# A change to a kernel

A Trainium2 kernel in raw Bass. Each change is traced through the code before it is run; then its result is given, and at the end why.

## The inputs

From the reference program:

~~~python
D_MODEL = 1024
BATCH = 1
SEQ = 256
DEPTH = 2
GRID_W = 64
CTX_LEN = 256
N_MIXERS = 2
D_FF = 4 * D_MODEL
N_MOD = 6
NORM_EPS = 1e-6
MLA_HEADS = 8
MLA_NOPE = 128
MLA_ROPE = 64
MLA_V = 128
MLA_Q_RANK = 384
MLA_KV_RANK = 256
ROPE_BASE = 10000.0
Q_BLOCK = 128
GLA_HEADS = 4
GLA_DK = D_MODEL // 2 // GLA_HEADS
GLA_DV = D_MODEL // GLA_HEADS
GLA_GATE_RANK = 16
GLA_TAU = 16.0
GLA_CHUNK = 64
D_FF_2 = 4 * D_MODEL
CONV_W = 3
ML_HEADS = 8
ML_DV = D_MODEL // ML_HEADS
ML_DQK = ML_DV // 2
ML_QK_COLS = 2 * ML_HEADS * ML_DQK
ML_QKV_COLS = ML_QK_COLS + ML_HEADS * ML_DV
ML_PROJ_COLS = ML_QKV_COLS + ML_HEADS * ML_DV
ML_CHUNK = 128
EPS = 1e-6
N_CONV_LAYERS = (DEPTH + N_MIXERS - 1) // N_MIXERS
N_MLSTM_LAYERS = DEPTH // N_MIXERS
_drawn_inputs = setup_inputs
def setup_inputs(seed=0):
    out = dict(first_inputs(seed))
    for name, value in second_inputs(seed + 1).items():
        if name != "x":
            out[name + "_2"] = value
    return out
def setup_inputs(seed=0):
    import zlib
    import numpy as np
    out = dict(_drawn_inputs(seed))
    spreads = {}
    factors = {'mla_g_q': 8.0,
     'mla_g_kv': 3.829,
     'gla_g_o': 46.477,
     'ml_norm_w_2': 50.682,
     'gla_b_gate': 3.088}
    for name, (base, spread) in spreads.items():
        noise = np.random.default_rng([zlib.crc32(name.encode()), seed]).standard_normal(out[name].shape)
        drawn = base * np.exp(spread * noise) if base else spread * noise
        out[name] = jnp.asarray(drawn.astype(out[name].dtype))
    for name, factor in factors.items():
        out[name] = (out[name] * factor).astype(out[name].dtype)
    return out
~~~

## The kernel

This version passes the check below. Parts that the changes do not touch are left out, as marked.

~~~python
import math
from contextlib import ExitStack
import numpy as np
import concourse.bass as bass
from concourse import mybir
F32 = mybir.dt.float32
F32R = mybir.dt.float32r
BF16 = mybir.dt.bfloat16
I32 = mybir.dt.int32
ALU = mybir.AluOpType
ACT = mybir.ActivationFunctionType
AX = mybir.AxisListType
# ... lines 13 to 22 left out
    at = [0]
# ... lines 24 to 56 left out
    half = 32
# ... lines 58 to 67 left out
class Table:
# ... lines 69 to 71 left out
    def put(self, key, mark):
        if self.counting:
            assert key not in self.value, key
            self.value[key] = mark
        assert self.value[key] == mark, key
    def __call__(self, *key):
        if self.counting and key not in self.value:
            return None, 0
        return self.value[key]
class Signal:
    def __init__(self, sem, at):
        self.sem, self.at, self.n = sem, at, 0
    def up(self, *key, by=1):
        self.n += by
        if key:
            self.at.put(key, (self.sem, self.n))
        return self.sem, by
    def last(self):
        return self.sem, self.n
# ... lines 91 to 99 left out
        self.banks, self.key, self.b, self.n = banks, key, b, n
# ... lines 101 to 105 left out
    def filled(self, part=0):
        return self.banks.full[self.b].up("full", part, *self.key)
    def full(self, part=0):
# ... lines 109 to 115 left out
        self.aps, self.full, self.empty, self.at = aps, full, empty, at
# ... lines 117 to 121 left out
    def take(self, *key):
        b = self.queue.pop(0)
        n = self.uses[b]
        self.uses[b] += 1
        if self.at.counting:
            assert key not in self.place, key
            self.place[key] = (b, n)
        assert self.place[key] == (b, n)
        return BankUse(self, key, b, n)
    def give(self, *uses):
        for u in uses:
            self.queue.append(u.b)
    def of(self, *key):
        b, n = self.place.get(key, (0, 0)) if self.at.counting else self.place[key]
        return BankUse(self, key, b, n)
class Ring:
    def __init__(self, bufs, at):
        self.bufs, self.at = bufs, at
# ... lines 140 to 144 left out
    def take(self, *key):
        i = self.n % len(self.bufs)
        self.n += 1
        self.place[key] = i
        self.order.append(key)
        return self.bufs[i]
# ... lines 151 to 156 left out
    def of(self, *key):
        return self.bufs[self.place.get(key, 0) if self.at.counting else self.place[key]]
    def free_after(self, key, event):
        self.freed[key] = event
class Tally:
    def then_inc(self, sem, by=1):
        return self
    def wait_ge(self, sem, value):
        return self
    def dma_start(self, *a, **k):
        return self
# ... lines 168 to 197 left out
    for li, part in ADA_ORDER:
# ... lines 199 to 215 left out
class Walk:
    def __init__(self, n_blocks, split, unit, close):
        self.n_blocks, self.split, self.unit, self.close = n_blocks, split, unit, close
        self.at = self.cut = 0
# ... lines 220 to 225 left out
        key, unit, end = self.units.pop(0)
# ... lines 227 to 238 left out
    def enter(self, li, which):
        self.rate = RATE[li][which]
        a, e = self.at, self.at + LENGTH[li][which]
        first, last = {(0, 0): (range(a + 5, a + 11), 4), (1, 0): (range(a + 1, a + 5), 16),
# ... lines 243 to 245 left out
        if self.at in self.quiet:
# ... lines 247 to 258 left out
    def ensure(self, *keys):
        for key in keys:
            self.open.add(key)
            while key not in self.done:
                if any(u[0] == key for u in self.units):
                    assert self.units[0][0] in self.open
                    self.step()
                else:
                    self.flush(9)
    def cut_next(self, pool=False):
        if self.cut < self.n_blocks:
            self.split(self.cut, pool)
            self.cut += 1
    def take(self):
        n = self.at
        while self.cut < min(n + NSPL, self.n_blocks):
            self.cut_next(self.low_by_pool)
        self.at += 1
        self.pump()
        return n
# ... lines 279 to 301 left out
        for kk in range(0, D, 256):
# ... lines 303 to 335 left out
class Kern:
    def __init__(self, nc, A, out, ctx):
        self.A, self.out = A, out
        self.at = at = Table()
        self.ctx, self.nc = ctx, nc
        self.signals = []
        def sig(name):
            self.signals.append(Signal(ctx.enter_context(nc.semaphore(name)), at))
            return self.signals[-1]
        def sem(name):
            return ctx.enter_context(nc.semaphore(name))
        aps = [ctx.enter_context(nc.psum_tensor(f"bank{i}", [128, 512], F32)) for i in range(8)]
# ... lines 348 to 354 stand in the diff
        self.rows_in = sig("rows_in")
        self.mla_in, self.gla_in, self.gla_in2 = sig("mla_consts_in"), sig("gla_consts_in"), sig("gla_gate_in")
        self.conv_in, self.ml_in, self.ml_in2 = sig("conv_taps_in"), sig("mlstm_consts_in"), sig("mlstm_norm_in")
        self.out_done = sig("out_done")
        self.w_hi, self.w_lo, self.w_lo_pool, self.w_used = sig("w_hi"), sig("w_lo"), sig("w_lo_pool"), sig("w_used")
        self.silu, self.direct_used = sig("silu"), sig("direct_used")
        self.ada_sum, self.bias_cols, self.mod_done, self.gate_rows = sig("ada_sum"), sig("bias_cols"), sig("mod_done"), sig("gate_rows")
        self.mean_in, self.rstd_in = sig("mean_in"), sig("rstd_in")
        self.sq_sum, self.row_made, self.hidden = sig("sq_sum"), sig("row_made"), sig("hidden")
        self.y_gated, self.x_dve = sig("y_gated"), sig("x_dve")
        self.u_hi, self.u_sq, self.u_lo = sig("u_hi"), sig("u_sq"), sig("u_lo")
        self.act_own, self.dve_own, self.pool_own = sig("act_own"), sig("dve_own"), sig("pool_own")
        self.cq_scaled, self.cq_hi, self.o_hi, self.roped = sig("cq_scaled"), sig("cq_hi"), sig("o_hi"), sig("roped")
        self.score_max, self.p_exp, self.p_scaled = sig("score_max"), sig("p_exp"), sig("p_scaled")
        self.log_act, self.gate, self.decay, self.k_end = sig("log_act"), sig("gate"), sig("decay"), sig("k_end")
        self.qk_scaled, self.state, self.att = sig("qk_scaled"), sig("state"), sig("att")
# ... lines 371 to 377 left out
    def lay_out(self):
        nc, ctx, at = self.nc, self.ctx, self.at
        def sb(name, shape, dt=F32, stack=ctx):
            return stack.enter_context(nc.sbuf_tensor(name, shape, dt))
        self.X = sb("X", [128, 4, D])
# ... lines 383 to 422 left out
        for li in range(4):
# ... lines 424 to 492 left out
        self.at.counting = False
# ... lines 494 to 503 left out
LAYERS = [
# ... lines 505 to 513 left out
NEXT = {(li, 2): (li, 1, LAYERS[li]["both"]) for li in range(4)}
NEXT.update({(li, 5): (li + 1, 0, True) for li in range(3)})
NEXT[3, 5] = None
def layer_tiles(li):
    return [0, 1, 2, 3] if LAYERS[li]["both"] else [2, 3]
def pe_program(pe, k):
    w, ps, at = Waits(pe), k.banks, k.at
    HHL = (k.HH, k.HL)
# ... lines 522 to 539 left out
    def close(c):
# ... lines 541 to 549 left out
        elif c[0] == "finish":
# ... lines 551 to 560 left out
            else:
                b = ps.take("mod", li, part, ch)
                w.wait_ge(*b.before())
                for i, ty in enumerate(types):
                    for m in range(4):
                        p = mm(b[:, i * 4 + m:i * 4 + m + 1], k.acc[:, n % 2, ty, m * 128:m * 128 + 128], k.ones[:, 0:1])
                p.then_inc(*b.filled())
# ... lines 568 to 577 stand in the diff
                    kk, c = kp * 2 + j, j * 256 + (t % 2) * 128
                    p = pe.transpose(b[:, c:c + 128], k.Y4[:, t, kk * 128:kk * 128 + 128], k.ident[:])
                if t % 2:
                    p.then_inc(*b.filled())
        return bs
    def hidden_ready(li, which):
        made = (0, 1) if which == 0 or LAYERS[li]["both"] else (1,)
        def ready(kt):
            for hf in made:
                w.wait_ge(*at("hidden", li, which, hf, kt // 2))
        return ready
    def proj_feat(key, nblocks, c0, c1, ready, first=0):
        for nb in range(first, first + nblocks):
            bs = [ps.take(*key, nb * 2), ps.take(*key, nb * 2 + 1)]
            for kk in range(2):
                n = walk.take()
                wh, wl = block_ready(n)
                for m in range(2):
                    w.wait_ge(*bs[m].before())
# ... lines 597 to 601 left out
                    if kk == 1:
                        p.then_inc(*bs[m].filled())
# ... lines 604 to 608 left out
    def proj_feat_halves(key, li, which, rest):
        slots = walk.take4(False)
        bs = [ps.take(*key, n) for n in range(4)]
        for hf in range(2):
            c = hf * 256
            for nb in range(2):
                for kk in range(2):
# ... lines 616 to 619 left out
                    for m in range(2):
                        b = bs[nb * 2 + m]
                        w.wait_ge(*b.before())
                        for q in range(4):
                            kt = kk * 4 + q
                            w.wait_ge(*at("hidden", li, which, hf, kt // 2))
# ... lines 626 to 636 left out
    def proj_tok_halves(key, tiles, li, which, rest):
        slots = walk.take4(False)
        bs = {t: ps.take(*key, 0, t) for t in tiles}
        for hf in range(len(tiles) // 2):
            for kk in range(4):
# ... lines 642 to 644 left out
                for t in (hf * 2, hf * 2 + 1):
                    w.wait_ge(*bs[t].before())
                    for q in range(2):
                        kt = kk * 2 + q
                        w.wait_ge(*at("hidden", li, which, hf, kk))
                        p = mm3(bs[t][:, :], (k.HH[:, kt, t * 128:t * 128 + 128], k.HL[:, kt, t * 128:t * 128 + 128]),
                                (wh[:, q, :], wl[:, q, :]), kt == 0, kt == 7)
                    if kk == 3:
                        p.then_inc(*bs[t].filled())
# ... lines 654 to 659 left out
    def proj_tok(key, src, tiles, ready, nhs=(0, 1), width=512, off=0, among={}):
        H1, H2 = src
        for nh in nhs:
            bs = {t: ps.take(*key, nh, t) for t in tiles}
            for kk in range(4):
                if kk in among:
                    among[kk]()
                n = walk.take()
                wh, wl = block_ready(n)
                for t in tiles:
                    w.wait_ge(*bs[t].before())
                    o = (t - off) * 128
                    for q in range(2):
                        kt = kk * 2 + q
                        ready(kt)
                        p = mm3(bs[t][:, 0:width], (H1[:, kt, o:o + 128], H2[:, kt, o:o + 128]),
                                (wh[:, q, 0:width], wl[:, q, 0:width]), kt == 0, kt == 7)
                    if kk == 3:
                        p.then_inc(*bs[t].filled())
                if kk == 3:
                    block_used_with(n, bs[tiles[-1]])
                else:
                    p.then_inc(*k.w_used.up("w used", n))
            ps.give(*[bs[t] for t in tiles])
    def gate_proj(key, ready):
# ... lines 685 to 688 left out
        for q in range(8):
            ready(q)
# ... lines 691 to 695 left out
    def proj_last(key, src, tiles, ready, off, among={}):
        H1, H2 = src
        li, part = key[1:]
        proj_tok(key, src, tiles, ready, nhs=(0,), off=off, among=among)
        walk.ensure((li, part))
        if part == 5:
# ... lines 702 to 716 stand in the diff
                    ready(kt)
                    p = mm3(b[:, :], (H1[:, kt, o:o + 128], H2[:, kt, o:o + 128]), (wh[:, q, :], wl[:, q, :]), kt == 0, kt == 7)
                if kk == 3:
                    p.then_inc(*b.filled())
# ... lines 721 to 724 left out
    def transition(li, part, allowed):
        key, nxt = ("y", li, part), NEXT[li, part]
# ... lines 727 to 729 left out
        nli, which, both = nxt
# ... lines 731 to 733 left out
    def rest(ahead=None):
        while pending:
            key, nli, which, both, allowed = pending.pop()
# ... lines 737 to 740 left out
    def mlp(li):
        tiles = layer_tiles(li)
        c0, N = tiles[0] * 128, len(tiles) * 128
        UH, UL = k.U[li]
        ready = hidden_ready(li, 1)
        if N == 256:
            rest()
        for q in range(4):
            if q == 0 and N == 512:
                proj_feat_halves(("u", li, q), li, 1, rest)
                proj_feat(("u", li, q), 2, c0, c0 + N, ready, first=2)
            else:
                proj_feat(("u", li, q), 4, c0, c0 + N, ready)
            def u_ready(kt, q=q):
                w.wait_ge(*at("u lo", li, q, kt))
            if q < 3:
# ... lines 757 to 770 stand in the diff
            w.wait_ge(*b.before())
            for t in range(4):
                if f == 5:
                    w.wait_ge(*ps.of("ckv", 0, t).is_empty())
                else:
                    w.wait_ge(*at("cq scaled", 0 if f < 3 else 1, t))
# ... lines 777 to 779 left out
        def rope(key, x, x_in):
            b = ps.take("rope", key)
            w.wait_ge(*b.before())
            w.wait_ge(*x_in)
# ... lines 784 to 885 left out
    def gla():
        ready = hidden_ready(1, 0)
# ... lines 888 to 901 left out
        w.wait_ge(*at("gla consts"))
# ... lines 903 to 943 left out
        for r in range(2):
            for hp in range(2):
                b = ps.take("gs0", r, hp)
                w.wait_ge(*b.before())
                w.wait_ge(*at("k end ctx", 1, 1))
# ... lines 949 to 959 left out
        for n, (r, i, t) in enumerate(SCAN):
# ... lines 961 to 972 left out
            for h in range(4):
                w.wait_ge(*OB[t][h // 2].before())
                first = (t, h // 2) not in started
# ... lines 976 to 1001 left out
        w.wait_ge(*at("gla gain"))
# ... lines 1003 to 1021 left out
        def o_ready(kt):
            w.wait_ge(*at("gla o lo", kt // 2))
        proj_last(("y", 1, 2), (k.gOH, k.gOL), [2, 3], o_ready, 2)
    def conv():
        ready = hidden_ready(2, 0)
        def rest_and_taps():
# ... lines 1028 to 1030 left out
            w.wait_ge(*at("conv taps"))
# ... lines 1032 to 1040 left out
        def o_ready(kt):
            w.wait_ge(*at("conv lo", kt))
        proj_last(("y", 2, 2), (k.BH, k.BL), [0, 1, 2, 3], o_ready, 0)
    def mlstm():
        ready = hidden_ready(3, 0)
# ... lines 1046 to 1077 left out
        def state(r, g2):
# ... lines 1079 to 1081 left out
            w.wait_ge(*at("mlstm set"))
# ... lines 1083 to 1100 left out
        w.wait_ge(*at("mlstm norm"))
# ... lines 1102 to 1107 left out
        def front(h, r):
# ... lines 1109 to 1120 left out
            w.wait_ge(*at("mlstm consts"))
# ... lines 1122 to 1208 left out
        def o_ready(kt):
            w.wait_ge(*at("mlstm o lo", kt // 2))
# ... lines 1211 to 1218 left out
    def direct(ch, part, among):
# ... lines 1220 to 1222 left out
        for kk in range(4):
# ... lines 1224 to 1233 left out
        at.put(("direct used", j), b.full())
# ... lines 1235 to 1240 left out
            p = pe.transpose(b[:, m * 2:m * 2 + 2], k.drow[ch][part][:, m * 128:m * 128 + 128], k.ident[0:2, 0:2])
        p.then_inc(*b.filled())
        ps.give(b)
    direct(0, 0, lambda: None)
# ... lines 1245 to 1256 stand in the diff
        transition(li, 2, [(li, 5)])
        walk.enter(li, 1)
        walk.allow(*AHEAD[li])
        if li == 1:
            walk.ensure((2, 0), (2, 1))
            rest(lambda: make(2, 0, 0))
        mlp(li)
        transition(li, 5, [(li + 1, 2)])
def act_program(act, k):
    w, ps, at = Waits(act), k.banks, k.at
# ... lines 1267 to 1277 left out
    walk = Walk(len(k.blocks), split, unit, close)
# ... lines 1279 to 1286 left out
    def prep(li, which, t, x):
        for half in range(2):
            w.wait_ge(*x[half])
            sum_of_squares(k.X[:, t, half * 512:half * 512 + 512], k.xsq[:, t, half:half + 1], k.sq_sum)
        at.put(("x sq", li, which, t), k.sq_sum.last())
    def make(li, which, hf, kps=range(4)):
        pi = 2 * which
        for kp in kps:
            b = ps.of("h", li, which, hf, kp)
            t1 = k.ta.take("h", li, which, hf, kp)
            w.wait_ge(*b.full())
            w.wait_ge(*k.ta.before())
            for part in (pi + which, pi + which + 1):
                w.wait_ge(*(at("mod", li, part) if li + which else at("mod half", kp // 2, part)))
            for j in range(2):
                kk = kp * 2 + j
                a = act.activation(t1[:, j * 256:j * 256 + 256], b[:, j * 256:j * 256 + 256], ACT.Identity,
                                   scale=k.mod[:, li % 2, pi + 1, hf, kk:kk + 1], bias=k.mod[:, li % 2, pi, hf, kk:kk + 1])
            a.then_inc(*b.emptied())
    def proj_feat(nblocks, out, first=0):
        for nb in range(first, first + nblocks):
            walk.take()
            walk.take()
            out(nb * 2)
            out(nb * 2 + 1)
    def proj_feat_halves(out, rest):
        walk.take4(False)
# ... lines 1314 to 1324 stand in the diff
            out(0, t)
    def proj_tok(tiles, out, nhs=(0, 1), among={}):
        for nh in nhs:
            for kk in range(4):
                if kk in among:
                    among[kk]()
                walk.take()
            if 4 in among:
                among[4]()
            for t in tiles:
                out(nh, t)
    def proj_last(li, part, tiles):
        proj_tok(tiles, y_out(li, part), nhs=(0,))
        walk.ensure((li, part))
# ... lines 1339 to 1341 left out
    def y_out(li, part):
        def out(nh, t):
# ... lines 1344 to 1347 left out
            at.put(("y sq", li, part, nh, t), k.sq_sum.last())
        return out
    pending = []
    def tile_done(li, part, t):
        y_out(li, part)(1, t)
        if NEXT[li, part] is not None:
            prep(NEXT[li, part][0], NEXT[li, part][1], t, [at("x", li, part, t, half) for half in range(2)])
    def transition(li, part, allowed):
        nxt = NEXT[li, part]
        if len(layer_tiles(li)) == 4:
            nli, which, both = nxt
            tile_done(li, part, 0)
            tile_done(li, part, 1)
# ... lines 1361 to 1379 stand in the diff
            nli, which, both = nxt
            y_out(li, part)(1, 2)
        else:
            tile_done(li, part, 2)
# ... lines 1384 to 1386 left out
        prep(nli, which, 2, [at("x", li, part, 2, half) for half in range(2)])
        walk.ensure((nli, 3 * which), (nli, 3 * which + 1))
# ... lines 1389 to 1391 left out
        prep(nli, which, 3, [at("x", li, part, 3, half) for half in range(2)])
# ... lines 1393 to 1400 left out
        tiles = layer_tiles(li)
# ... lines 1402 to 1436 left out
    def mla():
# ... lines 1438 to 1450 left out
        def turned(f):
# ... lines 1452 to 1454 left out
            act.activation(oh, b[:, :], ACT.Copy, scale=k.gcol[:, f:f + 1]).then_inc(*k.cq_hi.up("cq hi", f))
# ... lines 1456 to 1514 left out
    def gla():
# ... lines 1516 to 1546 left out
        proj_tok([0, 1, 2, 3], v_out, nhs=(0,))
        log_gates((0, 1))
        proj_tok([0, 1, 2, 3], v_out, nhs=(1,))
# ... lines 1550 to 1556 left out
        proj_feat(1, q_out, first=1)
        def decays(n):
# ... lines 1559 to 1562 left out
            if n == 0:
                w.wait_ge(*at("k end ctx", 1, 1))
# ... lines 1565 to 1607 left out
        def gated(fp):
            w.wait_ge(*at("gla z", fp))
            act.activation(k.gOH[:, fp * 2:fp * 2 + 2, :], k.gzt[fp % 2][:, :].rearrange("p (k n) -> p k n", k=2),
                           ACT.Copy).then_inc(*k.o_hi2.up("gla o hi", fp))
        walk.low_by_pool = True
# ... lines 1613 to 1619 left out
        walk.low_by_pool = False
        proj_last(1, 2, [2, 3])
    def conv():
        def c_out(n):
# ... lines 1624 to 1627 left out
            if g:
                w.wait_ge(*at("conv lo", n - 2))
            act.activation(k.cv[i][:], b[:, :], ACT.Copy).then_inc(*b.emptied())
        def b_out(n):
            w.wait_ge(*at("conv gated", n))
            act.activation(k.BH[:, n, :], k.cv[n % 2][:], ACT.Copy).then_inc(*k.conv_hi.up("conv hi", n))
# ... lines 1634 to 1643 left out
    def mlstm():
# ... lines 1645 to 1687 left out
        proj_tok([0, 1, 2, 3], v_out, nhs=(0,), among={2: gates, 4: lambda: rows(0)})
        proj_feat(1, q_out)
        rows(1)
        proj_tok([0, 1, 2, 3], v_out, nhs=(1,), among={4: lambda: state(0, 0)})
        state(1, 0)
        proj_feat(1, q_out, first=1)
# ... lines 1694 to 1726 left out
        def gated_high(fp):
            w.wait_ge(*at("mlstm z", fp))
            act.activation(k.mOH[:, fp * 2:fp * 2 + 2, :], k.mzt[fp % 2][:, :].rearrange("p (k n) -> p k n", k=2),
                           ACT.Copy).then_inc(*k.o_hi2.up("mlstm o hi", fp))
        walk.low_by_pool = True
# ... lines 1732 to 1752 left out
        walk.low_by_pool = False
        proj_last(3, 2, [2, 3])
    b = ps.of("silu")
    w.wait_ge(*b.full())
    act.activation(k.silu_t[:, 0:32], b[:, 0:32], ACT.Exp, scale=-1.0).then_inc(*own.up("silu exp"))
    def direct_out(ch, part):
        b = ps.of("direct", ch, part)
# ... lines 1760 to 1774 stand in the diff
    walk.allow((0, 3), (0, 4), (0, 2))
    mixers = (mla, gla, conv, mlstm)
    for li in range(4):
        walk.enter(li, 0)
        mixers[li]()
# ... lines 1780 to 1782 left out
        if li == 1:
            walk.ensure((2, 0), (2, 1))
            rest()
            make(2, 0, 0)
        mlp(li)
        transition(li, 5, [(li + 1, 2)])
def dve_program(dve, k):
    w, ps, at = Waits(dve), k.banks, k.at
# ... lines 1791 to 1803 left out
        li, part, ch, kk, types = u[1:]
# ... lines 1805 to 1844 left out
        return k.mod_done.last() if part in (1, 4) else b.is_empty()
# ... lines 1846 to 1868 left out
    walk = Walk(len(k.blocks), split, unit, close)
    def mean(dst, parts, *key):
        dve.tensor_scalar(dst, parts[:, 0:1], parts[:, 1:2], D * EPS, ALU.add, ALU.add).then_inc(*k.mean_in.up("mean", *key))
    def prep(li, which, t):
        w.wait_ge(*at("x sq", li, which, t))
        mean(k.st[:, t, 2:3], k.xsq[:, t, :], "x", li, which, t)
        w.wait_ge(*at("rstd", "x", li, which, t))
        for half in range(2):
            c = half * 512
            dve.tensor_scalar(k.Y4[:, t, c:c + 512], k.X[:, t, c:c + 512], k.st[:, t, 3:4], 32.0, ALU.mult,
                              ALU.mult).then_inc(*k.row_made.up("row", li, which, t, half))
    def make(li, which, hf, kps=range(4)):
        for kp in kps:
            b = ps.of("h", li, which, hf, kp)
            t3 = k.ta.of("h", li, which, hf, kp)[:, :].rearrange("p (k n) -> p k n", k=2)
            oh = k.HH[:, kp * 2:kp * 2 + 2, hf * 256:hf * 256 + 256]
            ol = k.HL[:, kp * 2:kp * 2 + 2, hf * 256:hf * 256 + 256]
            w.wait_ge(*b.is_empty())
            dve.tensor_copy(oh, t3).then_inc(*own.up())
            w.wait_ge(*own.last())
            dve.tensor_tensor(ol, t3, oh.bitcast(F32), ALU.subtract).then_inc(*k.hidden.up("hidden", li, which, hf, kp))
            k.ta.free_after(("h", li, which, hf, kp), ("hidden", li, which, hf, kp))
    def residual(li, part, t):
        for nh in range(2):
            w.wait_ge(*at("y sq", li, part, nh, t))
        mean(k.st[:, t, 0:1], k.ysq[:, t, :], "y", li, part, t)
        gated_out(li, part, 1, t)
        w.wait_ge(*at("rstd", "y", li, part, t))
        for half in range(2):
            w.wait_ge(*at("gated", li, part, half, t))
            x = k.X[:, t, half * 512:half * 512 + 512]
            dve.scalar_tensor_tensor(out=x, in0=k.Y4[:, t, half * 512:half * 512 + 512], scalar=k.st[:, t, 1:2], in1=x,
                                     op0=ALU.mult, op1=ALU.add).then_inc(*k.x_dve.up("x", li, part, t, half))
    def proj_feat(nblocks, out, first=0):
        for nb in range(first, first + nblocks):
            walk.take()
            walk.take()
            out(nb * 2)
            out(nb * 2 + 1)
    def proj_feat_halves(out, rest):
        walk.take4(False)
# ... lines 1910 to 1920 stand in the diff
            out(0, t)
    def proj_tok(tiles, out, nhs=(0, 1), among={}):
        for nh in nhs:
            for kk in range(4):
                if kk in among:
                    among[kk]()
                walk.take()
            if 4 in among:
                among[4]()
            for t in tiles:
                out(nh, t)
    def proj_last(li, part, tiles):
        proj_tok(tiles, y_out(li, part), nhs=(0,))
        walk.ensure((li, part))
# ... lines 1935 to 1970 left out
    def tile_done(li, part, t):
        y_out(li, part)(1, t)
        residual(li, part, t)
        if NEXT[li, part] is not None:
            prep(NEXT[li, part][0], NEXT[li, part][1], t)
    def transition(li, part, allowed):
        nxt = NEXT[li, part]
        if len(layer_tiles(li)) == 4:
            nli, which, both = nxt
            tile_done(li, part, 0)
            tile_done(li, part, 1)
# ... lines 1982 to 2002 stand in the diff
            nli, which, both = nxt
            y_out(li, part)(1, 2)
        else:
            tile_done(li, part, 2)
            tile_done(li, part, 3)
            return
        residual(li, part, 2)
        walk.cut_next()
        prep(nli, which, 2)
        walk.ensure((nli, 3 * which), (nli, 3 * which + 1))
        y_out(li, part)(1, 3)
        walk.cut_next()
        residual(li, part, 3)
        walk.cut_next()
        prep(nli, which, 3)
# ... lines 2018 to 2025 left out
        tiles = layer_tiles(li)
# ... lines 2027 to 2046 left out
    def mla():
# ... lines 2048 to 2053 left out
        def mean_square(j, n):
            w.wait_ge(*at("cq sq", j))
            dve.tensor_scalar(k.st_cq[:, j, 1, :], k.st_cq[:, j, 0, :], 1.0 / n, EPS, ALU.mult,
                              ALU.add).then_inc(*k.mean_in.up("mean", "cq", j))
        def normed(j, c0, n):
            w.wait_ge(*at("rstd", "cq", j))
            for t in range(4):
                dve.tensor_scalar(k.CQ[:, t, c0:c0 + n], k.CQ[:, t, c0:c0 + n], k.st_cq[:, j, 2, t:t + 1], None,
                                  ALU.mult).then_inc(*k.cq_scaled.up("cq scaled", j, t))
        def turned(f):
# ... lines 2064 to 2067 left out
            else:
                oh, ol = (k.CQH[:, f, :], k.CQL[:, f, :]) if f < 3 else (k.CKH[:, f - 3, :], k.CKL[:, f - 3, :])
                w.wait_ge(*at("cq hi", f))
                dve.scalar_tensor_tensor(out=ol, in0=b[:, :], scalar=k.gcol[:, f:f + 1], in1=oh.bitcast(F32), op0=ALU.mult,
                                         op1=ALU.subtract).then_inc(*b.emptied())
        proj_tok([0, 1, 2, 3], nothing, nhs=(0,))
        mean_square(0, 384)
        normed(0, 0, 384)
        proj_tok([0, 1, 2, 3], nothing, nhs=(0,))
# ... lines 2077 to 2080 left out
        def rope(key, x):
            b = ps.of("rope", key)
            w.wait_ge(*b.full())
            w.wait_ge(*at("mla consts"))
# ... lines 2085 to 2105 left out
        def scores(h):
            i = h % 2
            parts = [(half, nk, P, t) for half, nk, P in ((1, 512, k.Pl), (0, 256, k.Pc)) for t in range(2)]
            for half, nk, P, t in parts:
# ... lines 2110 to 2112 left out
                dve.reduce_max(st[:, 0:1], b[:, 0:nk], AX.X).then_inc(*own.up())
# ... lines 2114 to 2152 left out
    def gla():
# ... lines 2154 to 2178 left out
        proj_tok([0, 1, 2, 3], v_out, nhs=(0,))
# ... lines 2180 to 2182 left out
        proj_tok([0, 1, 2, 3], v_out, nhs=(1,))
        for r in range(2):
            for t in range(2):
                w.wait_ge(*ps.of("gke", r, t).is_empty())
                w.wait_ge(*ps.of("gk", 0, t).is_empty())
                dve.tensor_tensor(k.gKE[:, r, t, :], k.gKE[:, r, t, :], k.gKC[:, t, :],
                                  ALU.mult).then_inc(*k.k_end.up("k end ctx", r, t))
# ... lines 2190 to 2193 left out
        proj_feat(1, nothing, first=1)
# ... lines 2195 to 2215 left out
        w.wait_ge(*at("gla consts"))
# ... lines 2217 to 2267 left out
        def gated(fp):
# ... lines 2269 to 2273 left out
            if fp >= 2:
                w.wait_ge(*at("gla o hi", fp - 2))
# ... lines 2276 to 2281 left out
            w.wait_ge(*at("gla o hi", fp))
            dve.tensor_tensor(k.gOL[:, fp * 2:fp * 2 + 2, :], z[:, :].rearrange("p (k n) -> p k n", k=2),
                              k.gOH[:, fp * 2:fp * 2 + 2, :].bitcast(F32), ALU.subtract).then_inc(*k.o_lo2.up("gla o lo", fp))
        walk.low_by_pool = True
# ... lines 2286 to 2292 left out
        walk.low_by_pool = False
        proj_last(1, 2, [2, 3])
    def conv():
# ... lines 2296 to 2330 left out
        def b_out(d):
# ... lines 2332 to 2337 left out
            w.wait_ge(*at("conv hi", d))
            dve.tensor_tensor(k.BL[:, d, :], cv[:], k.BH[:, d, :].bitcast(F32), ALU.subtract).then_inc(*k.conv_lo.up("conv lo", d))
# ... lines 2340 to 2347 left out
    def mlstm():
# ... lines 2349 to 2362 left out
        dve.memset(k.VCe[:, :, :, 128:129], 1.0).then_inc(*k.zeroed.up("mlstm set"))
# ... lines 2364 to 2367 left out
        def gates():
            b = ps.of("mg")
            w.wait_ge(*b.full())
            w.wait_ge(*at("mlstm consts"))
# ... lines 2372 to 2379 left out
        def rows(r):
# ... lines 2381 to 2387 left out
            w.wait_ge(*at("mlstm set"))
# ... lines 2389 to 2392 left out
            dve.reduce_max(k.msm[:, r, 0:1], AA, AX.X).then_inc(*own.up())
# ... lines 2394 to 2428 left out
        proj_tok([0, 1, 2, 3], v_out, nhs=(0,), among={2: gates, 4: lambda: rows(0)})
# ... lines 2430 to 2436 left out
        proj_tok([0, 1, 2, 3], v_out, nhs=(1,), among={4: second_keys})
# ... lines 2438 to 2441 left out
        proj_feat(1, nothing, first=1)
        weighted_keys(1, 1, (0, 1))
        proj_feat(1, kt_out)
        def front(h, r):
            b = ps.of("mD", h, r)
            w.wait_ge(*b.full())
            w.wait_ge(*at("mlstm consts"))
# ... lines 2449 to 2495 left out
        def gated(fp):
# ... lines 2497 to 2501 left out
            if fp >= 2:
                w.wait_ge(*at("mlstm o hi", fp - 2))
# ... lines 2504 to 2509 left out
        def gated_low(fp):
            z = k.mzt[fp % 2]
            w.wait_ge(*at("mlstm o hi", fp))
            dve.tensor_tensor(k.mOL[:, fp * 2:fp * 2 + 2, :], z[:, :].rearrange("p (k n) -> p k n", k=2),
                              k.mOH[:, fp * 2:fp * 2 + 2, :].bitcast(F32), ALU.subtract).then_inc(*k.o_lo2.up("mlstm o lo", fp))
        walk.low_by_pool = True
# ... lines 2516 to 2547 left out
        walk.low_by_pool = False
# ... lines 2549 to 2554 left out
    w.wait_ge(*own.last())
    dve.tensor_tensor(k.sc[:].rearrange("p a k -> p (a k)"), b[:, 0:32], k.silu_t[:, 64:96], ALU.mult).then_inc(*b.emptied())
    at.put(("silu",), b.is_empty())
    def direct_out(ch, part):
# ... lines 2559 to 2575 stand in the diff
    walk.allow((0, 3), (0, 4), (0, 2))
    mixers = (mla, gla, conv, mlstm)
    for li in range(4):
        walk.enter(li, 0)
        mixers[li]()
# ... lines 2581 to 2583 left out
        if li == 1:
            walk.ensure((2, 0), (2, 1))
            rest()
            make(2, 0, 0)
        mlp(li)
        transition(li, 5, [(li + 1, 2)])
def pool_program(pool, k):
    w, ps, at, A = Waits(pool), k.banks, k.at, k.A
# ... lines 2592 to 2603 left out
    def load(li, part, ch, kk):
# ... lines 2605 to 2609 left out
        pool.dma_start(k.ada[m % NADA][:], src).then_inc(*k.ada_in[m % NADA].up("ada in", m, by=16))
# ... lines 2611 to 2613 left out
        li, part, ch, kk, types = u[1:]
# ... lines 2615 to 2622 left out
    def close(c):
        if c[0] == "rows":
# ... lines 2625 to 2628 left out
            pool.dma_start(k.gb[0:48, 0, 0:128], layer(li, "bia").rearrange("(r p) -> r p", p=128)).then_inc(*k.rows_in.up(by=16))
            pool.dma_start(k.gb[0:32, 1, 0:128],
                           layer(li, "g").rearrange("a (r p) -> (a r) p", p=128)).then_inc(*k.rows_in.up("rows", li, by=16))
    def gate_in(li, part, ch):
# ... lines 2633 to 2637 left out
        pool.dma_start(k.gb[:, 0, :],
                       layer(li, "bia")[c0:c0 + 512].partition_broadcast(128)).then_inc(*k.rows_in.up(by=16))
        src = layer(li, "g")[gi][ch * 512:ch * 512 + 512].partition_broadcast(128)
        pool.dma_start(k.gb[:, 1, :], src).then_inc(*k.rows_in.up("gate in", li, part, ch, by=16))
        gb_used[:] = [("gate rows", li, part, ch)]
    walk = Walk(len(k.blocks), split, unit, close)
# ... lines 2644 to 2661 left out
    def prep(li, which, t):
        power(t, 2, "x", li, which, t)
# ... lines 2664 to 2667 left out
    def transition(li, part, allowed):
        nxt = NEXT[li, part]
        if len(layer_tiles(li)) == 4:
            nli, which, both = nxt
# ... lines 2672 to 2676 left out
        else:
# ... lines 2678 to 2681 left out
            nli, which, both = nxt
# ... lines 2683 to 2704 left out
    def mla():
        pool.dma_start(k.cs[:, 0, :], k.cap("cos")[0:64, :]).then_inc(*k.mla_in.up(by=16))
        pool.dma_start(k.cs[:, 1, :], k.cap("sin")[0:64, :]).then_inc(*k.mla_in.up(by=16))
        pool.dma_start(k.rot, k.cap("rot")[0:64, :]).then_inc(*k.mla_in.up(by=16))
        pool.dma_start(k.grow[0:3, :], A["mla_g_q"][0].rearrange("(r p) -> r p", p=128)).then_inc(*k.mla_in.up(by=16))
        pool.dma_start(k.grow[3:5, :], A["mla_g_kv"][0].rearrange("(r p) -> r p", p=128)).then_inc(
            *k.mla_in.up("mla consts", by=16))
        for j in range(2):
            takes(4)
            w.wait_ge(*at("mean", "cq", j))
            pool.tensor_tensor(k.st_cq[:, j, 2, :], k.st_cq[:, j, 1, :], k.minus_half[:, 0:4],
                               ALU.pow).then_inc(*k.rstd_in.up("rstd", "cq", j))
        takes(16)
        proj_last(0, 2)
    def gla():
# ... lines 2720 to 2722 left out
        pool.dma_start(k.cst[:].rearrange("p a n -> p (a n)"), A["consts"][:, a:a + 1152]).then_inc(*k.gla_in.up(by=16))
        pool.dma_start(k.gor, A["gla_g_o"][0].rearrange("(r p) -> r p", p=128)).then_inc(*k.gla_in.up("gla consts", by=16))
        at.put(("gla gain",), k.gla_in.last())
        w.wait_ge(*at("gate set"))
        for r in range(2):
            pool.dma_start(k.w2p[16 * r:16 * r + 16, r, :], A["gla_w_gate2"][0, r]).then_inc(*k.gla_in2.up(by=16))
            pool.dma_start(k.w2p[32:33, r, :], A["gla_b_gate"][0:1, r, :]).then_inc(*k.gla_in2.up(by=16))
# ... lines 2730 to 2732 left out
        for t in range(2):
            d = pool.dma_start(k.X[:, t, :], A["ctx_2"][t * 128:t * 128 + 128, :])
            d.then_inc(*k.ctx2_in.up(by=16))
# ... lines 2736 to 2741 left out
        walk.low_by_pool = True
# ... lines 2743 to 2745 left out
        walk.low_by_pool = False
        proj_last(1, 2)
    def conv():
# ... lines 2749 to 2751 left out
    def mlstm():
        halves(rest)
        w.wait_ge(*ps.of("mk", 0, 1).full())
        pool.dma_start(k.msk[:].rearrange("p a b n -> p (a b n)"), k.cap("mmask")).then_inc(*k.ml_in.up(by=16))
        pool.dma_start(k.sel[:].rearrange("p a n -> p (a n)"), k.cap("sel")[0:8, :]).then_inc(*k.ml_in.up(by=16))
# ... lines 2757 to 2772 left out
        walk.low_by_pool = True
# ... lines 2774 to 2782 left out
        walk.low_by_pool = False
        proj_last(3, 2)
    pool.dma_start(k.ones[:], k.cap("ones")).then_inc(*k.ones_in.up("ones", by=16))
# ... lines 2786 to 2793 left out
    mixers = (mla, gla, conv, mlstm)
    for li in range(4):
# ... lines 2796 to 2800 left out
        if li == 1:
# ... lines 2802 to 2804 left out
            pool.dma_start(k.cwr[:], A["conv_w_2"][0].rearrange("a (r p) -> (a r) p", p=128)).then_inc(
                *k.conv_in.up("conv taps", by=16))
        mlp(li)
        transition(li, 5, [(li + 1, 2)])
def sp_program(sp, k):
    w, at, A = Waits(sp), k.at, k.A
    sp.dma_start(k.ident[:], k.cap("ident")).then_inc(*k.ident_in.up("ident", by=16))
    for i, name in enumerate(("c_ctx", "c", "c_ctx_2", "c_2")):
        sp.dma_start(k.crow[:, i, :], A[name]).then_inc(*k.c_in.up(by=16))
    at.put(("c",), k.c_in.last())
    for j in range(NDIRECT):
        kk, c0 = j % 4, (j // 4 % 2) * D + (j // 8) * 512
        if j >= NRAW:
            w.wait_ge(*at("direct used", j - NRAW))
# ... lines 2819 to 2830 stand in the diff
            w.wait_ge(*at("w hi", n - NRAW))
            w.wait_ge(*at("w lo", n - NRAW))
        else:
            w.wait_ge(*at("direct used", j - NRAW))
        a, c = k.size(n)
        to = k.raw[j % NRAW][:, 0:a * c].rearrange("p (a n) -> p a n", a=a)
        if len(k.blocks[n].shape) == 4:
            sp.dma_start(to[:, :, 0:c // 2], k.blocks[n][:, :, 0, :]).then_inc(*k.raw_in[j % NRAW].up(by=16))
            sp.dma_start(to[:, :, c // 2:c], k.blocks[n][:, :, 1, :]).then_inc(*k.raw_in[j % NRAW].up("raw", j, by=16))
        else:
            sp.dma_start(to, k.blocks[n]).then_inc(*k.raw_in[j % NRAW].up("raw", j, by=16))
    for t in range(2):
        for half in range(2):
            c = half * 512
            w.wait_ge(*at("x", 3, 5, 2 + t, half))
            sp.dma_start(k.out[t * 128:t * 128 + 128, c:c + 512], k.X[:, 2 + t, c:c + 512]).then_inc(*k.out_done.up(by=16))
# ... lines 2847 to 2898 left out
~~~

## The check

Each version is built for the chip and then run in the instruction-level simulator with its race detector on. The run must end, and the outputs must be finite and agree with the reference within bounds. A version can fail by a data race, a semaphore race, a deadlock, NaN or inf, wrong values, a read of memory that it has not written, or a refusal by the build. The simulator fills memory that was never written with NaN and refuses most reads of bytes that still belong to an earlier tile.

## Change 1, to the kernel above

~~~diff
--- before.py
+++ after.py
@@ -348,7 +348,7 @@
         self.banks = Banks(aps, [sig(f"bank_full{i}") for i in range(8)], [sem(f"bank_empty{i}") for i in range(8)], at)
         self.blocks = list(weight_stream(A))
         self.ident_in, self.ones_in, self.c_in = sig("ident_in"), sig("ones_in"), sig("c_in")
-        self.x_in = [sig("x_ctx_in"), sig("x_lat_in")]
+        self.x_in = [sig(f"x_in{t}") for t in range(4)]
         self.ctx2_in = sig("ctx2_in")
         self.raw_in = [sig(f"raw_in{i}") for i in range(NRAW)]
         self.ada_in = [sig(f"ada_in{i}") for i in range(NADA)]
@@ -568,10 +568,10 @@
                 ps.give(b)
             at.put(("acc used", n), b.full())
     walk = Walk(len(k.blocks), split, unit, close)
-    def make(li, which, hf):
-        bs = [ps.take("h", li, which, hf, kp) for kp in range(4)]
+    def make(li, which, hf, kps=range(4)):
+        bs = [ps.take("h", li, which, hf, kp) for kp in kps]
         for t in (hf * 2, hf * 2 + 1):
-            for kp, b in enumerate(bs):
+            for kp, b in zip(kps, bs):
                 w.wait_ge(*b.before())
                 w.wait_ge(*at("row", li, which, t, kp // 2))
                 for j in range(2):
@@ -702,15 +702,20 @@
             walk.ensure(*NEED_NEXT[li])
         slots = walk.take4()
         for t in tiles:
+            def first_hidden():
+                nli, which, both = NEXT[li, part]
+                ps.give(ps.of(*key, 1, 0), ps.of(*key, 1, 1))
+                walk.ensure((nli, 3 * which), (nli, 3 * which + 1))
+                ps.give(*make(nli, which, 0))
+            four = t == 3 and len(tiles) == 4
+            if four and part == 2:
+                first_hidden()
             b = ps.take(*key, 1, t)
             w.wait_ge(*b.before())
             o = (t - off) * 128
             for kk in range(4):
-                if kk == 2 and t == 3 and len(tiles) == 4:
-                    nli, which, both = NEXT[li, part]
-                    ps.give(ps.of(*key, 1, 0), ps.of(*key, 1, 1))
-                    walk.ensure((nli, 3 * which), (nli, 3 * which + 1))
-                    ps.give(*make(nli, which, 0))
+                if four and part == 5 and kk == 2:
+                    first_hidden()
                 wh, wl = block_ready(slots[kk])
                 for q in range(2):
                     kt = kk * 2 + q
@@ -757,14 +762,14 @@
                 proj_tok(("y", li, 5 if q == 3 else (5, q)), (UH, UL), tiles, u_ready, off=tiles[0])
             else:
                 proj_last(("y", li, 5), (UH, UL), tiles, u_ready, tiles[0])
-    def mla():
+    def mla(later):
         ready = hidden_ready(0, 0)
         b = ps.take("gcol")
         w.wait_ge(*b.before())
         w.wait_ge(*at("mla consts"))
         pe.transpose(b[:, 0:5], k.grow[:], k.ident[0:5, 0:5]).then_inc(*b.filled())
         ps.give(b)
-        proj_tok(("cq",), HHL, [0, 1, 2, 3], ready, nhs=(0,), width=384)
+        proj_tok(("cq",), HHL, [0, 1, 2, 3], ready, nhs=(0,), width=384, among={1: lambda: ps.give(*later)})
         def turned(f):
             wd = 128 if f < 5 else 64
             b = ps.take("cqT", f)
@@ -1245,12 +1250,12 @@
     direct(0, 1, lambda: columns(0, 0))
     close(("columns", 0))
     direct(1, 0, lambda: columns(0, 1))
-    first = make(0, 0, 0)
+    ps.give(*make(0, 0, 0, range(0, 2)), *make(0, 0, 1, range(0, 2)))
     direct(1, 1, lambda: columns(1, 0))
+    later = [*make(0, 0, 0, range(2, 4)), *make(0, 0, 1, range(2, 4))]
     columns(1, 1)
-    ps.give(*make(0, 0, 1), *first)
     walk.allow((0, 3), (0, 4), (0, 2))
-    mixers = (mla, gla, conv, mlstm)
+    mixers = (lambda: mla(later), gla, conv, mlstm)
     for li in range(4):
         walk.enter(li, 0)
         mixers[li]()
@@ -1314,11 +1319,13 @@
         rest()
         walk.cut_next()
         walk.cut_next()
+        walk.cut_next()
         for n in range(4):
             out(n)
     def proj_tok_halves(tiles, out, rest):
         walk.take4(False)
         rest()
+        walk.cut_next()
         walk.cut_next()
         walk.cut_next()
         for t in tiles:
@@ -1361,19 +1368,16 @@
             walk.ensure((nli, 3 * which), (nli, 3 * which + 1))
             y_out(li, part)(1, 2)
             make(nli, which, 0, range(0, 2))
+            if not which:
+                walk.cut_next()
+            make(nli, which, 0, range(2, 4))
+            if which:
+                walk.cut_next()
+            prep(nli, which, 2, [at("x", li, part, 2, half) for half in range(2)])
             walk.cut_next()
-            make(nli, which, 0, range(2, 3))
-            if which:
-                make(nli, which, 0, range(3, 4))
-                walk.cut_next()
-            else:
-                walk.cut_next()
-                make(nli, which, 0, range(3, 4))
-            prep(nli, which, 2, [at("x", li, part, 2, half) for half in range(2)])
             y_out(li, part)(1, 3)
             walk.cut_next()
             prep(nli, which, 3, [at("x", li, part, 3, half) for half in range(2)])
-            walk.cut_next()
             pending.append((nli, which, allowed))
             return
         elif nxt is not None:
@@ -1760,15 +1764,17 @@
         w.wait_ge(*b.full())
         act.activation(k.drow[ch][part], b[0:2, :], ACT.Copy).then_inc(*b.emptied())
     direct_out(0, 0)
-    for t in range(4):
-        prep(0, 0, t, [at("x0", t // 2)] * 2)
+    for t in range(2):
+        prep(0, 0, t, [at("x0", t)] * 2)
     direct_out(0, 1)
+    for t in range(2, 4):
+        prep(0, 0, t, [at("x0", t)] * 2)
     direct_out(1, 0)
-    make(0, 0, 0, range(0, 2))
+    for hf in range(2):
+        make(0, 0, hf, range(0, 2))
     walk.cut_next()
     walk.cut_next()
     direct_out(1, 1)
-    make(0, 0, 1, range(0, 2))
     for kp in range(2, 4):
         make(0, 0, 0, range(kp, kp + 1))
         make(0, 0, 1, range(kp, kp + 1))
@@ -1910,11 +1916,13 @@
         rest()
         walk.cut_next()
         walk.cut_next()
+        walk.cut_next()
         for n in range(4):
             out(n)
     def proj_tok_halves(tiles, out, rest):
         walk.take4(False)
         rest()
+        walk.cut_next()
         walk.cut_next()
         walk.cut_next()
         for t in tiles:
@@ -1982,21 +1990,18 @@
             walk.ensure((nli, 3 * which), (nli, 3 * which + 1))
             y_out(li, part)(1, 2)
             make(nli, which, 0, range(0, 2))
-            walk.cut_next()
-            make(nli, which, 0, range(2, 3))
+            if not which:
+                walk.cut_next()
+            make(nli, which, 0, range(2, 4))
+            residual(li, part, 2)
             if which:
-                make(nli, which, 0, range(3, 4))
                 walk.cut_next()
-            else:
-                walk.cut_next()
-                make(nli, which, 0, range(3, 4))
-            residual(li, part, 2)
             prep(nli, which, 2)
             y_out(li, part)(1, 3)
             walk.cut_next()
             residual(li, part, 3)
+            walk.cut_next()
             prep(nli, which, 3)
-            walk.cut_next()
             pending.append((nli, which, allowed))
             return
         elif nxt is not None:
@@ -2559,17 +2564,19 @@
         b = ps.of("dcol", ch, part)
         bv = b[:, 0:8].rearrange("p (m t) -> p t m", t=2)
         at.put(("mod half", ch, part), columns_out(0, part, b, ch * 4, [bv[:, ty, :] for ty in range(2)], (0, 1)))
-    for t in range(4):
+    for t in range(2):
         prep(0, 0, t)
     close(("columns", 0))
     direct_out(0, 0)
+    for t in range(2, 4):
+        prep(0, 0, t)
     direct_out(0, 1)
-    make(0, 0, 0, range(0, 2))
+    for hf in range(2):
+        make(0, 0, hf, range(0, 2))
     direct_out(1, 0)
     walk.cut_next()
     walk.cut_next()
     direct_out(1, 1)
-    make(0, 0, 1, range(0, 2))
     for kp in range(2, 4):
         make(0, 0, 0, range(kp, kp + 1))
         make(0, 0, 1, range(kp, kp + 1))
@@ -2819,12 +2826,10 @@
         sp.dma_start(k.raw[j % NRAW][:].rearrange("p (k n) -> p k n", k=2),
                      A["ada_w"][0][kk * 256:kk * 256 + 256, c0:c0 + 512].rearrange("(k p) n -> p k n", p=128)).then_inc(
                          *k.raw_in[j % NRAW].up("raw", j, by=16))
-        if j == 3:
-            for t in range(4):
-                x = A["ctx"] if t < 2 else A["x"]
-                sp.dma_start(k.X[:, t, :], x[(t % 2) * 128:(t % 2) * 128 + 128, :]).then_inc(*k.x_in[t // 2].up(by=16))
-            for half in range(2):
-                at.put(("x0", half), k.x_in[half].last())
+        if j in (4, 6, 8, 10):
+            t = j // 2 - 2
+            x = A["ctx"] if t < 2 else A["x"]
+            sp.dma_start(k.X[:, t, :], x[(t % 2) * 128:(t % 2) * 128 + 128, :]).then_inc(*k.x_in[t].up("x0", t, by=16))
     for n in range(len(k.blocks)):
         j = NDIRECT + n
         if n >= NRAW:
~~~

### Trace

1. Hunks in order.
- `k.x_in`: two signals become four, `x_in0..3`.
- PE `make` gains `kps`; only those kp banks are taken.
- PE `proj_last`: `first_hidden` runs before t=3's bank is taken when part is 2, and still at kk=2 when part is 5.
- PE `mla(later)`: four held banks are given back in an `among` hook at kk=1.
- PE start: kp 0-1 of both halves, `direct(1,1)`, then kp 2-3 of both halves kept as `later`.
- ACT and DVE `*_halves`: three cuts instead of two.
- ACT and DVE `transition`: three cuts instead of four, moved around `make` and `prep`.
- ACT and DVE start: `prep` is split 2+2 and `make(0,0,1,0..1)` comes earlier.
- SP: X tiles load after j = 4, 6, 8, 10, with key `("x0", t)`.

2. Do the X waits cover their loads? SP runs `.then_inc(*k.x_in[t].up("x0", t, by=16))`, one DMA per semaphore, so the value is 16. The Trainium skill (DMA page) says only the full 16 means landed, and advises one semaphore per transfer in flight. ACT waits on `at("x0", t)` for t = 0..3, all four recorded. DVE reads `k.X[:, t]` only after `x sq`, then `mean`, then `rstd`, so it follows ACT's wait. With j running over 4 groups of 4, j=10 exists. Two more semaphores are few, as far as the printed list shows.

3. Can SP's delayed X loads starve ACT? The load of t=3 sits behind raw j=10, which waits on `direct used` of 10-NRAW. NRAW is not printed. With NRAW = 4 that is j=6, in `direct(0,1)`. ACT runs `prep` 2 and 3 after `direct_out(0,1)`, so that group has already finished. Tile 1 is behind j=6 and needs used 2, in `direct(0,0)`, while ACT begins prep only after `direct_out(0,0)`. PE's `direct(0,1)` has the hook `columns(0,0)`, fed by ACT's first copy. No cycle.

4. DVE now closes the columns between prep 1 and prep 2. It needs the rows DMA from the pool queue. If the pool ran all four preps before that load, the pool would wait for mean 2 while DVE waited for rows. The pool's start lines are left out, so this cannot be settled on the page. No printed line shows such an order.

5. Startup banks, by the printed takes, taking one each for silu and the column close: silu 0, direct(0,0) 1, direct(0,1) 2, columns(0,0) 3, close 4, direct(1,0) 5, columns(0,1) 6. The makes take 7, 0, 1, 3 and give them back. `direct(1,1)` takes 2, columns(1,0) takes 4. `later` takes 6, 5, 7, 0. Banks 7 and 0 hold h(hf0, kp0-1), emptied by ACT's makes. ACT's makes come before its `direct_out(1,1)` and need only `mod half 0`, made by DVE's `direct_out(0,*)` ahead of its own makes. `columns(1,1)` takes 1 and gcol takes 3, both emptied by ACT's hf1 make.

6. Does `later` lead to a circular wait? ACT's kp 2-3 makes need `mod half 1`, hence PE's `columns(1,1)`. PE issues that right after the `later` transposes, which need only `before()` and rows t 0..3. DVE made those rows before its `make`. PE never waits for the `later` banks to be emptied before `columns(1,1)`.

7. Does the pool of banks run empty? After gcol is given back, free = 4, 2, 1, 3 and cq takes all four; `later` holds the rest. At kk=0 `walk.take()` may pump; a closing unit would call `ps.take("mod", ...)` on an empty queue. The mod bank is taken only when a chunk closes, after its kk units. At kk=1 `among[kk]()` gives four banks before `walk.take()`. RATE is not printed, but a chunk closing on the very first pump is not indicated.

8. The `later` banks, once given, are reused only behind `before()`. `ready(kt)` waits on `hidden` for both halves, so cq kk=1 cannot read HH early. Ring `ta`: ACT takes hf0 kp0,1, hf1 kp0,1, then kp2 hf0/hf1, kp3. DVE frees in that same order, and its four early makes stand before `direct_out(1,0)`. ACT's wait for a slot is therefore met.

9. `first_hidden` for part 2 (four-tile layers). y(1,0), y(1,1), y(1,2) have been issued; PE gives the first two and ensures mod, then transposes rows of t 0 and 1. ACT and DVE finish `tile_done` 0 and 1 without y(1,3). Their `ensure` precedes `y_out(1,2)`, so PE's mod partners arrive. Queue without mod or gate closes: f4, y00, y01, y02 go to h; t=3 takes y03, emptied by DVE's `gated_out` of (0, 3). With the gate banks of `walk.ensure((li, part))` shifting the queue, in layer 0 it takes the second gate's bank, emptied in DVE's `close`. The name `b` is rebound after the hook, so the matmul output is correct. The closure runs in its own iteration, so `part` and `key` are current.

10. Cuts for part 2 (`which` = 1). A cut may need a slot that t=3 releases at kk=0. ACT: make 0-1, make 2-3, then cut. PE has all four kp transposes issued before t=3 and needs no further ACT work than emptied banks. Cutting before the makes could have been awkward; the `if which` placement avoids it. For part 5, PE does t=3 kk 0 and 1 first, and ACT/DVE cut after make 0-1. That release is already on PE's path.

11. ACT/DVE skew. ACT's second cut is before `y_out(1,3)`, DVE's after. DVE low halves wait on ACT highs, already issued. ACT's third cut precedes prep 3, which waits for DVE's residual 3; DVE's third cut follows residual 3 and needs ACT's third high, issued earlier. No cycle. Both engines make three cuts.

12. Halves: 4+2 becomes 3+3. The third cut may need a slot released in the second half pass. `rest()` before the cuts supplies hidden half 1, and PE's four output banks are already taken, so PE releases without `out`. Whether `take4` requires an extra block depends on left-out lines; an extra cut there would need only transition slots already consumed. The pool's cut counter is likewise unprinted; later takes bring every walk to n+NSPL before the low_by_pool windows.

13. Weighing. No certain fault is found in the printed lines. The riskiest items are the empty bank queue during cq kk=0, closed by `among={1: lambda: ps.give(*later)}`, and the pool's unseen start order. Values are arithmetically unchanged. The forecast is a pass; a hang at start is the main alternative.

Verdict before the run: it passes the check (chance of passing: 80 in 100).

### Result

The version passed the check.

## Why change 1 passed

A near version failed with a semaphore race:

~~~text
SemaphoreRace: Activation (I-1891) waits for semaphore $119 x_ctx_in >= 16, which can be met by SP (I-63) (incremented it to 16) and also by SP (I-68) (incremented it to 32): on hardware the wait may pass after either.
~~~

From that version to this one:

~~~diff
--- before.py
+++ after.py
@@ -349,5 +349,5 @@
         self.blocks = list(weight_stream(A))
         self.ident_in, self.ones_in, self.c_in = sig("ident_in"), sig("ones_in"), sig("c_in")
-        self.x_in = [sig("x_ctx_in"), sig("x_lat_in")]
+        self.x_in = [sig(f"x_in{t}") for t in range(4)]
         self.ctx2_in = sig("ctx2_in")
         self.raw_in = [sig(f"raw_in{i}") for i in range(NRAW)]
@@ -2830,5 +2830,5 @@
             t = j // 2 - 2
             x = A["ctx"] if t < 2 else A["x"]
-            sp.dma_start(k.X[:, t, :], x[(t % 2) * 128:(t % 2) * 128 + 128, :]).then_inc(*k.x_in[t // 2].up("x0", t, by=16))
+            sp.dma_start(k.X[:, t, :], x[(t % 2) * 128:(t % 2) * 128 + 128, :]).then_inc(*k.x_in[t].up("x0", t, by=16))
     for n in range(len(k.blocks)):
         j = NDIRECT + n
~~~

The easiest break is the start-up load of X. The old kernel shared one semaphore per pair of tiles, but both its keys were recorded with `k.x_in[half].last()` after both loads, so every wait asked for the final 32. The change waits per tile, `[at("x0", t)] * 2`, and ACT can meet tile 0's wait while tile 1's load is already out. SP places raw loads and `direct used` waits between the X loads, but never waits for an X load itself.

The near version kept `k.x_in[t // 2]`. Its message names the pair: ACT I-1891 waits for `x_ctx_in >= 16`, which SP I-63 (to 16) or SP I-68 (to 32) can meet. The Trainium skill's DMA page gives the chip's reason: up to 16 engines each add 1, so two DMAs in flight on one semaphore can fill the count before the first has landed. ACT could then square stale bytes of tile 0.

Here `k.x_in = [sig(f"x_in{t}") for t in range(4)]` with `.then_inc(*k.x_in[t].up("x0", t, by=16))` gives each semaphore one DMA, and 16 is its full count. DVE reads X behind `x sq`, so it inherits ACT's wait. The reordered bank takes and cuts ended without a race or hang in the simulator; that settles nothing about the chip.

The trace in hindsight. The forecast was right. Step 2 decided it: one DMA per semaphore, the full 16 waited for, and DVE behind ACT through `x sq`; the first of these is exactly what the near version lacks. The last step, however, ranked the bank queue and the pool's start order as the riskiest items, not this semaphore. Step 3 assumed `NRAW = 4`; step 4 left the pool's order open; step 5's bank numbers rest on the unprinted queue set-up and the left-out give in `direct`; step 7 guessed that no chunk closes on the first pump; step 12 rested on the unprinted `take4`. The pass settles, for the simulated run, that none of these ends in a hang or a build refusal; it does not confirm the individual bank numbers.

To carry over. When a wait for a whole group of DMAs is split into one wait per DMA, check that each wait has its own semaphore; a shared one is sound only when every increment that the wait does not count is ordered after the wait or after the increments that it counts.
